# A change to a kernel

A Trainium2 kernel in Tile. Each change is traced through the code before it is run; then its result is given, and at the end why.

## The inputs

From the reference program:

~~~python
D_MODEL = 1024
BATCH = 1
SEQ = 512
DEPTH = 1
D_MIX = D_MODEL
D_CONV = 512
N_CONV_GROUPS = 8
CONV_WIDTH = 3
N_HEADS = 8
HEAD_DIM = 64
D_ATTN = N_HEADS * HEAD_DIM
D_IN = 3 * D_CONV + 3 * D_ATTN
MOBA_BLOCK = 256
MOBA_TOPK = 3
Q_CHUNK = 64
N_GROUPS = 4
EXPERTS_PER_GROUP = 8
N_EXPERTS = N_GROUPS * EXPERTS_PER_GROUP
TOP_K_INNER = 2
D_EXPERT = 512
DISPATCH_BLOCK = 256
PLE_DIM = 256
LN_EPS = 1e-5
DEEPNORM_ALPHA = (2 * DEPTH) ** 0.25
DEEPNORM_BETA = (8 * DEPTH) ** -0.25
kernel_name = "hymba_conv_moba_hmoe_deepnorm"
_drawn_inputs = setup_inputs
def setup_inputs(seed: int = 0) -> dict:
    key = jax.random.key(seed)
    ks = jax.random.split(key, 20)
    f32 = jnp.float32
    nrm = lambda k, shape, sc: jax.random.normal(k, shape, f32) * sc
    L = DEPTH
    return {
        "x": nrm(ks[0], (BATCH, SEQ, D_MODEL), 1.0),
        "p": nrm(ks[1], (DEPTH, BATCH, SEQ, PLE_DIM), 1.0),
        "w_in": nrm(ks[2], (L, D_MODEL, D_IN), D_MODEL ** -0.5),
        "w_conv": nrm(ks[3], (L, CONV_WIDTH, D_CONV), CONV_WIDTH ** -0.5),
        "w_out": nrm(ks[4], (L, D_MIX, D_MODEL), D_MIX ** -0.5 * DEEPNORM_BETA),
        "ln1_g": 1.0 + nrm(ks[5], (L, D_MODEL), 0.02),
        "ln1_b": nrm(ks[6], (L, D_MODEL), 0.02),
        "w_router_g": nrm(ks[7], (L, D_MODEL, N_GROUPS), D_MODEL ** -0.5),
        "b_router_g": nrm(ks[8], (L, N_GROUPS), 0.01),
        "w_router_e": nrm(ks[9], (L, D_MODEL, N_EXPERTS), D_MODEL ** -0.5),
        "b_router_e": nrm(ks[10], (L, N_EXPERTS), 0.01),
        "w_gate": nrm(ks[11], (L, N_EXPERTS, D_MODEL, D_EXPERT), D_MODEL ** -0.5),
        "w_up": nrm(ks[12], (L, N_EXPERTS, D_MODEL, D_EXPERT), D_MODEL ** -0.5),
        "w_down": nrm(ks[13], (L, N_EXPERTS, D_EXPERT, D_MODEL), D_EXPERT ** -0.5 * DEEPNORM_BETA),
        "w_ple_gate": nrm(ks[14], (L, D_MODEL, D_MODEL), D_MODEL ** -0.5),
        "w_ple_proj": nrm(ks[15], (L, PLE_DIM, D_MODEL), PLE_DIM ** -0.5 * DEEPNORM_BETA),
        "ln2_g": 1.0 + nrm(ks[16], (L, D_MODEL), 0.02),
        "ln2_b": nrm(ks[17], (L, D_MODEL), 0.02),
    }
def setup_inputs(seed=0):
    import zlib
    import numpy as np
    out = dict(_drawn_inputs(seed))
    spreads = {}
    factors = {'b_router_g': 21.743, 'b_router_e': 8.0, 'ln2_g': 8.181, 'ln2_b': 8.22}
    for name, (base, spread) in spreads.items():
        noise = np.random.default_rng([zlib.crc32(name.encode()), seed]).standard_normal(out[name].shape)
        drawn = base * np.exp(spread * noise) if base else spread * noise
        out[name] = __import__('jax').numpy.asarray(drawn.astype(out[name].dtype))
    for name, factor in factors.items():
        out[name] = (out[name] * factor).astype(out[name].dtype)
    return out
~~~

## The kernel

This version passes the check below.

~~~python
from collections import deque
from contextlib import ExitStack
import concourse.bass as bass
import concourse.tile as tile
from concourse import mybir
from concourse._compat import with_exitstack
F32 = mybir.dt.float32
F32R = mybir.dt.float32r
BF16 = mybir.dt.bfloat16
I32 = mybir.dt.int32
U32 = mybir.dt.uint32
AF = mybir.ActivationFunctionType
ALU = mybir.AluOpType
AX = mybir.AxisListType
P = 128
T = 512
NT = T // P
D = 1024
KD = D // P
NH = 8
HD = 64
NE = 32
EPG = 8
FE = 512
CAP = 64
NBLK = T // CAP
GE = 4
NG = NE // GE
NP = NE // 2
NR = 8 + NE
ALPHA = 2.0 ** 0.25
EPS = 1e-5
NEG = -1.0e30
SEL = 1024.0
N_SLOTS = 23
PLE = {1: 3, 3: 2, 5: 2, 7: 2, 9: 2, 11: 2, 13: 2, 14: 1}
C_ID = 0
C_TRI = C_ID + P
C_MASK = C_TRI + P
C_IOTA = C_MASK + P
C_EIOTA = C_IOTA + CAP
C_GIOTA = C_EIOTA + NE
C_SMOD = C_GIOTA + NE
C_KEY = C_SMOD + 1
C_KE = C_KEY + (NBLK - 1) * NE
C_KO = C_KE + (NBLK - 1) * NE
C_END = C_KO + (NBLK - 1) * NE
class Big:
    def __init__(self, s, t):
        self.s, self.t = s, t
def quarter(t, i):
    return t[:, i * 512:(i + 1) * 512]
class Slots:
    def __init__(self, pool, n):
        self.pool, self.q, self.n = pool, deque(range(n)), 0
    def take(self, shape, dtype=F32):
        s = self.q.popleft()
        self.n += 1
        return Big(s, self.pool.tile(list(shape), dtype, tag=f"u{s}", name=f"big{self.n}"))
    def give(self, *bigs):
        for b in bigs:
            self.q.append(b.s)
    def left(self):
        return len(self.q)
@with_exitstack
def hybrid_moe_layer_kernel(ctx: ExitStack, tc: tile.TileContext, xT, xtok, pT, w_in, w_conv, w_out, ln1, w_r,
                            b_r, w_e, w_pg, w_pp, ln2, cst, out):
    nc = tc.nc
    ctx.enter_context(tc.manual_schedule())
    cpool = ctx.enter_context(tc.tile_pool(name="cpool", bufs=1))
    upool = ctx.enter_context(tc.tile_pool(name="upool", bufs=1))
    spool = ctx.enter_context(tc.tile_pool(name="spool", bufs=2))
    psum = ctx.enter_context(tc.tile_pool(name="psum", bufs=1, space=bass.MemoryType.PSUM))
    slots = Slots(upool, N_SLOTS)
    banks = {"mm": 2, "s": 3, "y": 2, "z": 1}
    def ps(tag):
        return psum.tile([P, 512], F32, tag=tag, name=f"ps_{tag}", bufs=banks[tag])
    def sm(name, shape, dtype=F32, bufs=2):
        return spool.tile(list(shape), dtype, tag=name, name=name, bufs=bufs)
    def split(hi, lo, raw):
        nc.scalar.copy(hi, raw)
        nc.vector.tensor_sub(lo, raw, hi.bitcast(F32))
    def mm3(o, ah, al, bh, bl, first, last):
        nc.tensor.matmul(o, ah, bh, start=first, stop=False)
        nc.tensor.matmul(o, ah, bl, start=False, stop=False)
        nc.tensor.matmul(o, al, bh, start=False, stop=last)
    queue = deque()
    loaded = {}
    closed = {("e", NP - 1, 9)}
    def pump(reserve, ahead=99):
        while queue and slots.left() > reserve and len(loaded) < ahead and queue[0][0] not in closed:
            key, src, shape = queue.popleft()
            b = slots.take(shape)
            if isinstance(src, list):
                for i, part in enumerate(src):
                    nc.sync.dma_start(b.t[:, i].rearrange("p (a n) -> p a n", a=2), part)
            else:
                nc.sync.dma_start(b.t[:, 0] if key == ("pt",) else b.t, src)
            loaded[key] = b
    wants, got = deque(), {}
    def claim(key, shape, dtype=F32):
        wants.append((key, shape, dtype))
    def serve(all_=True):
        while wants and slots.left():
            key, shape, dtype = wants.popleft()
            got[key] = slots.take(shape, dtype)
        if all_ and not wants:
            pump(0)
    def grab(key):
        if key not in got:
            serve(False)
        return got.pop(key)
    def need(key):
        while key not in loaded:
            pump(slots.left() - 1)
        return loaded.pop(key)
    cs = cpool.tile([P, C_END], F32, name="cs")
    wconv = cpool.tile([P, 4, 3], F32, name="wconv")
    wr = cpool.tile([P, KD, NR], F32, name="wr")
    br = cpool.tile([NR, 1], F32, name="br")
    ident = cs[:, C_ID:C_ID + P]
    iota = cs[:, C_IOTA:C_IOTA + CAP]
    eiota = cs[:, C_EIOTA:C_EIOTA + NE]
    giota = cs[:, C_GIOTA:C_GIOTA + NE]
    smod = cs[:, C_SMOD:C_SMOD + 1]
    identb = cpool.tile([P, P], BF16, name="identb")
    trib = cpool.tile([P, P], BF16, name="trib")
    maskb = cpool.tile([P, P], BF16, name="maskb")
    onesb = cpool.tile([P, P], BF16, name="onesb")
    lnc = cpool.tile([P, 2], F32, name="lnc")
    zerob = cpool.tile([P, P], BF16, name="zerob")
    nc.gpsimd.memset(onesb, 1.0)
    nc.gpsimd.memset(zerob, 0.0)
    nc.gpsimd.memset(lnc[:, 0:1], EPS)
    nc.gpsimd.memset(lnc[:, 1:2], -0.5)
    order = [6, 8, 10, 7, 9, 11, 0, 2, 4, 1, 3, 5]
    xr = [slots.take([P, 4, T]) for _ in range(2)]
    w0 = slots.take([P, KD, 256])
    first = [(0, 1), (1, 2), (2, 4), (4, 6), (6, 8)]
    for k, e in first:
        nc.sync.dma_start(xr[k // 4].t[:, k % 4:k % 4 + e - k], xT[:, k:e])
        nc.sync.dma_start(w0.t[:, k:e], w_in[order[0]][:, k:e])
    for c in order[1:]:
        queue.append((("w", c), w_in[c], [P, KD, 256]))
    pump(0, 2)
    nc.sync.dma_start(cs, cst)
    nc.sync.dma_start(wconv, w_conv)
    nc.sync.dma_start(wr, w_r)
    nc.sync.dma_start(br, b_r)
    for j in (2, 3):
        queue.append((("wo", j), w_out[j], [P, 2, D]))
    for j in range(2):
        queue.append((("x", j), xtok[j], [P, 2, D]))
    for j in (0, 1):
        queue.append((("wo", j), w_out[j], [P, 2, D]))
    queue.append((("ln1",), ln1.broadcast_to([P, 2 * D]), [P, 2 * D]))
    tasks = {}
    for n in sorted(PLE):
        t = sum(len(v) for v in tasks.values())
        tasks[n] = list(range(t, t + PLE[n]))
    for n in range(NP):
        if 0 in tasks.get(n, []):
            queue.append((("pt",), pT, [P, 2, 2, T]))
            queue.append((("pp",), w_pp, [P, 2, D]))
        for t in tasks.get(n, []):
            if t % NT == 0:
                queue.append((("pg", t // NT), w_pg[t // NT], [P, KD, 256]))
        for u in range(12):
            src = w_e[n, u]
            if n == NP - 1 and u >= 8:
                h, q = divmod(u - 8, 2)
                src = [w_e[n, 8 + 2 * q + i][:, :, h * 512:(h + 1) * 512] for i in range(2)]
            queue.append((("e", n, u), src, [P, 2, D]))
    queue.append((("ln2",), ln2.broadcast_to([P, 2 * D]), [P, 2 * D]))
    xh = [slots.take([P, 4, T], F32R) for _ in range(2)]
    xl = [slots.take([P, 4, T], F32R) for _ in range(2)]
    wh = slots.take([P, KD, 256], F32R)
    wl = slots.take([P, KD, 256], F32R)
    for k, e in first:
        a, b = k // 4, slice(k % 4, k % 4 + e - k)
        split(xh[a].t[:, b], xl[a].t[:, b], xr[a].t[:, b])
        split(wh.t[:, k:e], wl.t[:, k:e], w0.t[:, k:e])
    slots.give(*xr, w0)
    nc.gpsimd.tensor_copy(identb, ident)
    nc.gpsimd.tensor_copy(trib, cs[:, C_TRI:C_TRI + P])
    nc.gpsimd.tensor_copy(maskb, cs[:, C_MASK:C_MASK + P])
    heads = {}
    vt = slots.take([P, NT, FE])
    yah = slots.take([P, 4, T], F32R)
    yal = slots.take([P, 4, T], F32R)
    att = {}
    ybank = {}
    def head_tiles(half):
        u = [slots.take([P, 4 * T], F32R) for _ in range(3)]
        for h in range(4):
            heads[4 * half + h] = [quarter(u[i].t, h) for i in range(3)]
        heads[("u", half)] = u
    def put_q(hp, o):
        for h in range(2):
            r, z = slice(64 * h, 64 * h + 64), slice(64 - 64 * h, 128 - 64 * h)
            q = heads[2 * hp + h][0]
            nc.scalar.activation(q[r], o[r], AF.Copy, scale=HD ** -0.5)
            nc.vector.scalar_tensor_tensor(q[z], o[r], HD ** -0.5, q[r].bitcast(F32), op0=ALU.mult, op1=ALU.subtract)
    def put_k(hp, o):
        for h in range(2):
            r, z = slice(64 * h, 64 * h + 64), slice(64 - 64 * h, 128 - 64 * h)
            _, kh, kl = heads[2 * hp + h]
            nc.scalar.copy(kh[r], o[r])
            nc.scalar.copy(kh[z], o[r])
            nc.vector.tensor_sub(kl[r], o[r], kh[r].bitcast(F32))
            nc.vector.tensor_sub(kl[z], o[r], kh[r].bitcast(F32))
    def att_bufs(n):
        return [quarter(att[n].t, 2 * (n % 2) + h) for h in range(2)]
    def att_scores(n):
        hp, i = divmod(n, 4)
        ks, kn = (i + 1) * P, max(i + 1, 2) * P
        s = [ps("s") for _ in range(2)]
        for h in range(2):
            q, kh, kl = heads[2 * hp + h]
            nc.tensor.matmul(s[h][:, 0:kn], q[:, i * P:ks], kh[:, 0:kn], start=True, stop=False)
            nc.tensor.matmul(s[h][:, 0:kn], q[:, i * P:ks], kl[:, 0:kn], start=False, stop=False)
            nc.tensor.matmul(s[h][:, i * P:ks], identb, maskb, start=False, stop=True)
        nm, den, rden = sm("nm", [P, 2]), sm("den", [P, 2]), sm("rden", [P, 2])
        if n % 2 == 0:
            att[n] = att[n + 1] = slots.take([P, 4 * T])
        pr = att_bufs(n)
        for h in range(2):
            nc.vector.tensor_reduce(nm[:, h:h + 1], s[h][:, 0:ks], axis=AX.X, op=ALU.max, negate=True)
            nc.scalar.activation(pr[h][:, 0:ks], s[h][:, 0:ks], AF.Exp, bias=nm[:, h:h + 1],
                                 accum_out=den[:, h:h + 1])
        nc.vector.reciprocal(rden, den)
        for h in range(2):
            nc.gpsimd.tensor_scalar(pr[h][:, 0:ks], pr[h][:, 0:ks], rden[:, h:h + 1], None, op0=ALU.mult)
    def att_turn(n):
        i = n % 4
        for h, p in enumerate(att_bufs(n)):
            t = ps("y")
            for j in range(i + 1):
                nc.tensor.transpose(t[:, j * P:(j + 1) * P], p[:, j * P:(j + 1) * P], ident)
            (nc.scalar.copy if h else nc.vector.tensor_copy)(p[:, 0:(i + 1) * P], t[:, 0:(i + 1) * P])
    def att_values(n):
        hp, i = divmod(n, 4)
        pts = att_bufs(n)
        if i == 0:
            ybank[hp] = ps("z")
        y = ybank[hp]
        for j in range(i + 1):
            for h in range(2):
                c = (2 * hp + h) * HD
                nc.tensor.matmul(y[64 * h:64 * h + 64, i * P:(i + 1) * P], vt.t[:, j, c:c + HD],
                                 pts[h][:, j * P:(j + 1) * P], start=(j == 0), stop=(j == i))
        if n % 2:
            slots.give(att[n])
        if i == 3 and hp % 2:
            slots.give(*heads[("u", hp // 2)])
        if i == 3:
            nc.scalar.copy(yah.t[:, hp], y)
            nc.vector.tensor_sub(yal.t[:, hp], y, yah.t[:, hp].bitcast(F32))
    pos = [0, 0, 0]
    def att_step(limit):
        a, b, c = pos
        if a < limit:
            att_scores(a)
            pos[0] += 1
        if b < a - 1 or a == limit and b < a:
            att_turn(b)
            pos[1] += 1
        if c < b:
            att_values(c)
            pos[2] += 1
    ych = ycl = None
    held = {}
    done_units = 0
    def conv(m):
        bc, hps = held[m // 2], held.pop(("h", m))
        b, c = quarter(bc.t, m % 2), quarter(bc.t, 2 + m % 2)
        ub = held["u"].t
        u = ub[:, (m % 2) * 1024:(m % 2) * 1024 + T + 2]
        nc.gpsimd.memset(u[:, 0:2], 0.0)
        nc.vector.tensor_mul(u[:, 2:2 + T], c, hps)
        nc.vector.tensor_scalar(c, u[:, 0:T], wconv[:, m, 0:1], None, op0=ALU.mult)
        nc.vector.scalar_tensor_tensor(c, u[:, 1:1 + T], wconv[:, m, 1:2], c, op0=ALU.mult, op1=ALU.add)
        nc.vector.scalar_tensor_tensor(c, u[:, 2:2 + T], wconv[:, m, 2:3], c, op0=ALU.mult, op1=ALU.add)
        nc.vector.tensor_mul(c, c, b)
        split(ych.t[:, m], ycl.t[:, m], c)
        if m % 2:
            slots.give(held.pop(m // 2))
    ready = {0: (wh, wl)}
    woh, wol = {}, {}
    def load_wo(j):
        raw = need(("wo", j))
        woh[j], wol[j] = slots.take([P, 2, D], F32R), slots.take([P, 2, D], F32R)
        split(woh[j].t, wol[j].t, raw.t)
        slots.give(raw)
    def ready_chunk(ci):
        raw = need(("w", order[ci]))
        h, l = slots.take([P, KD, 256], F32R), slots.take([P, KD, 256], F32R)
        split(h.t, l.t, raw.t)
        slots.give(raw)
        ready[ci] = (h, l)
    for ci, c in enumerate(order):
        kind, half = "BChqkv"[c // 2], c % 2
        wh, wl = ready.pop(ci)
        if ci + 1 < len(order):
            ready_chunk(ci + 1)
        if ci >= len(order) - 2:
            load_wo(ci - len(order) + 4)
        if kind == "q":
            head_tiles(half)
        if kind == "B":
            if half == 0:
                ych = slots.take([P, 4, T], F32R)
                ycl = slots.take([P, 4, T], F32R)
                held["u"] = slots.take([P, 4 * T])
            held[half] = slots.take([P, 4 * T])
        pump(3, 2)
        if ci == 0:
            pair = [ps("mm") for _ in range(2)]
            for k in range(KD):
                a, b = k // 4, k % 4
                for m in range(2):
                    ws = slice(m * P, (m + 1) * P)
                    mm3(pair[m], wh.t[:, k, ws], wl.t[:, k, ws], xh[a].t[:, b], xl[a].t[:, b], k == 0, k == KD - 1)
            for m in range(2):
                put_q(m, pair[m])
        elif kind == "v":
            for tp in range(2):
                o = ps("mm")
                for s in range(2):
                    tt = 2 * tp + s
                    for k in range(KD):
                        a, b = k // 4, k % 4
                        ts = slice(tt * P, (tt + 1) * P)
                        mm3(o[:, s * 256:(s + 1) * 256], xh[a].t[:, b, ts], xl[a].t[:, b, ts], wh.t[:, k], wl.t[:, k],
                            k == 0, k == KD - 1)
                    att_step(done_units)
                nc.scalar.copy(vt.t[:, 2 * tp:2 * tp + 2, half * 256:(half + 1) * 256],
                               o.rearrange("p (a n) -> p a n", a=2))
            done_units += 8
        else:
            for m in range(2):
                o = ps("mm")
                for k in range(KD):
                    a, b = k // 4, k % 4
                    ws = slice(m * P, (m + 1) * P)
                    mm3(o, wh.t[:, k, ws], wl.t[:, k, ws], xh[a].t[:, b], xl[a].t[:, b], k == 0, k == KD - 1)
                    if k % 4 == 3:
                        att_step(done_units)
                if kind == "q":
                    put_q(2 * half + m, o)
                elif kind == "k":
                    put_k(2 * half + m, o)
                elif kind in "BC":
                    nc.scalar.copy(quarter(held[half].t, m + 2 * (kind == "C")), o)
                else:
                    held[("h", 2 * half + m)] = o
                    conv(2 * half + m)
        slots.give(wh, wl)
    while pos[2] < 16:
        att_step(16)
    slots.give(*xh, *xl, vt, held["u"])
    def project(tt, half, yh, yl, js):
        o = ps("mm")
        ts, cs_ = slice(tt * P, (tt + 1) * P), slice(half * 512, (half + 1) * 512)
        for k in range(4):
            j, r = js[k // 2], k % 2
            mm3(o, yh.t[:, k, ts], yl.t[:, k, ts], woh[j].t[:, r, cs_], wol[j].t[:, r, cs_], k == 0, k == 3)
        return o
    xres = [need(("x", j)) for j in range(2)]
    def row(tt, half=None):
        t = xres[tt // 2].t[:, tt % 2]
        return t if half is None else t[:, half * 512:(half + 1) * 512]
    for tt in range(NT):
        for half in range(2):
            o = project(tt, half, yah, yal, (2, 3))
            r = row(tt, half)
            nc.vector.scalar_tensor_tensor(r, r, ALPHA, o, op0=ALU.mult, op1=ALU.add)
        if tt == 0:
            load_wo(0)
            load_wo(1)
    slots.give(yah, yal, *(w[j] for j in (2, 3) for w in (woh, wol)))
    def norm(t, st, g, b):
        mv, rs = sm("mv", [P, 2]), sm("rs", [P, 1])
        nc.vector.bn_aggr(mv, st)
        nc.gpsimd.tensor_tensor(rs, mv[:, 1:2], lnc[:, 0:1], op=ALU.add)
        nc.gpsimd.tensor_tensor(rs, rs, lnc[:, 1:2], op=ALU.pow)
        nc.vector.scalar_tensor_tensor(t, t, mv[:, 0:1], g, op0=ALU.subtract, op1=ALU.mult)
        nc.vector.scalar_tensor_tensor(t, t, rs, b, op0=ALU.mult, op1=ALU.add)
    x1h = [slots.take([P, 2, D], F32R) for _ in range(2)]
    x1l = [slots.take([P, 2, D], F32R) for _ in range(2)]
    x1T = [slots.take([P, KD, 2 * P]) for _ in range(2)]
    ln1t = need(("ln1",))
    rm = cpool.tile([P, NT, NE], F32, name="rm")
    rmb = cpool.tile([P, NT, NE], BF16, name="rmb")
    mb = cpool.tile([P, NT, NE], BF16, name="mb")
    wtok = cpool.tile([P, NT, NE], F32, name="wtok")
    def mix_row(tt):
        st = sm("st", [P, 2, 6])
        for half in range(2):
            o = project(tt, half, ych, ycl, (0, 1))
            r = row(tt, half)
            nc.vector.tensor_add(r, r, o)
            nc.vector.bn_stats(st[:, half], r)
        norm(row(tt), st, ln1t.t[:, 0:D], ln1t.t[:, D:2 * D])
    def turn_row(tt):
        t = row(tt)
        for q in range(2):
            o = ps("y")
            for k in range(4):
                c = 4 * q + k
                nc.tensor.transpose(o[:, k * P:(k + 1) * P], t[:, c * P:(c + 1) * P], ident)
            (nc.vector.tensor_copy if tt == NT - 1 and q else nc.scalar.copy)(
                x1T[tt // 2].t[:, 4 * q:4 * q + 4, (tt % 2) * P:(tt % 2 + 1) * P], o.rearrange("p (k n) -> p k n", k=4))
        h, l = x1h[tt // 2].t[:, tt % 2], x1l[tt // 2].t[:, tt % 2]
        nc.scalar.copy(h, t)
        nc.gpsimd.tensor_sub(l, t, h.bitcast(F32))
        if tt % 2:
            slots.give(xres[tt // 2])
    def logits(tt):
        o = ps("z")
        for k in range(KD):
            nc.tensor.matmul(o[0:NR, 0:P], wr[:, k], x1T[tt // 2].t[:, k, (tt % 2) * P:(tt % 2 + 1) * P],
                             start=(k == 0), stop=(k == KD - 1))
        lt = sm("lt", [NR, P])
        nc.scalar.activation(lt, o[0:NR, 0:P], AF.Identity, bias=br)
        o = ps("s")
        nc.tensor.transpose(o[:, 0:NR], lt, ident[0:NR, 0:NR])
        return o
    wsp = cpool.tile([P, NT, NE, 2], F32R, name="wsp")
    lgs = cpool.tile([P, NT, 4], F32, name="lgs")
    gtop = cpool.tile([P, NT, 8], F32, name="gtop")
    etop = cpool.tile([P, NT, 8], F32, name="etop")
    jf = cpool.tile([P, NT, 2], F32, name="jf")
    m1 = cpool.tile([P, NT, NE], F32, name="m1")
    def route(tt, o):
        i8, gf, le, j8 = sm("i8", [P, 8], U32), sm("gf", [P, 1]), sm("le", [P, NE]), sm("j8", [P, 8], U32)
        nc.vector.max(gtop[:, tt], o[:, 0:8])
        nc.vector.max_index(i8, gtop[:, tt], o[:, 0:8])
        nc.vector.tensor_copy(gf, i8[:, 0:1])
        nc.vector.tensor_scalar(le, giota, gf, NEG, op0=ALU.not_equal, op1=ALU.mult)
        nc.vector.tensor_add(le, le, o[:, 8:NR])
        nc.vector.max(etop[:, tt], le)
        nc.vector.max_index(j8, etop[:, tt], le)
        nc.vector.tensor_copy(jf[:, tt], j8[:, 0:2])
        nc.vector.tensor_scalar(m1[:, tt], eiota, jf[:, tt, 0:1], None, op0=ALU.is_equal)
        nc.vector.scalar_tensor_tensor(mb[:, tt], eiota, jf[:, tt, 1:2], m1[:, tt], op0=ALU.is_equal, op1=ALU.add)
        nc.vector.tensor_copy(lgs[:, tt], o[:, 0:4])
    def token_weights():
        eg, sg, dl = sm("eg", [P, NT, 4], bufs=1), sm("sg", [P, NT], bufs=1), sm("dl", [P, NT], bufs=1)
        nc.vector.tensor_sub(eg, lgs, gtop[:, :, 0:1].to_broadcast([P, NT, 4]))
        nc.vector.tensor_sub(dl, etop[:, :, 1], etop[:, :, 0])
        nc.scalar.activation(eg, eg, AF.Exp)
        nc.scalar.activation(dl, dl, AF.Exp)
        w2 = sm("w2", [P, 2, NT], bufs=1)
        nc.vector.tensor_reduce(sg, eg, axis=AX.X, op=ALU.add)
        nc.vector.scalar_tensor_tensor(sg, dl, 1.0, sg, op0=ALU.add, op1=ALU.mult)
        nc.vector.reciprocal(w2[:, 0], sg)
        nc.vector.tensor_mul(w2[:, 1], w2[:, 0], dl)
        nc.vector.tensor_sub(wtok, mb, m1)
        nc.vector.tensor_mul(wtok, wtok, w2[:, 1, :, None].to_broadcast([P, NT, NE]))
        nc.vector.tensor_mul(m1, m1, w2[:, 0, :, None].to_broadcast([P, NT, NE]))
        nc.vector.tensor_add(wtok, wtok, m1)
        nc.vector.tensor_copy(wsp[:, :, :, 0], wtok)
        nc.vector.tensor_sub(wsp[:, :, :, 1], wtok, wsp[:, :, :, 0].bitcast(F32))
    def rank(tt):
        r = ps("s")
        nc.tensor.matmul(r[:, 0:NE], trib, mb[:, tt], start=True, stop=(tt == 0))
        for t2 in range(tt):
            nc.tensor.matmul(r[:, 0:NE], onesb, mb[:, t2], start=False, stop=(t2 == tt - 1))
        nc.vector.scalar_tensor_tensor(rm[:, tt], mb[:, tt], SEL, r[:, 0:NE], op0=ALU.mult, op1=ALU.add)
        nc.vector.tensor_scalar(rmb[:, tt], rm[:, tt], -SEL, None, op0=ALU.add)
    ple = {}
    def halve(hi, lo, n):
        a = 2 * D // n
        f = lambda t: t.rearrange("p a b -> p (a b)") if len(t.shape) == 3 else t
        hi, lo = f(hi), f(lo)
        for i in range(n):
            c = slice(i * a, (i + 1) * a)
            nc.scalar.copy(hi[:, c], lo[:, c])
            nc.vector.tensor_sub(lo[:, c].bitcast(F32R), lo[:, c], hi[:, c].bitcast(F32))
            yield
    def ple_task(n):
        c, tt = divmod(n, NT)
        if n == 0:
            ple["pt"], ple["pp"] = need(("pt",)), need(("pp",))
        if tt == 0:
            ple["pg"] = need(("pg", c))
        cc = slice(c * 256, (c + 1) * 256)
        o = ps("s")
        for k in range(KD):
            nc.tensor.matmul(o[:, 0:256], x1T[tt // 2].t[:, k, (tt % 2) * P:(tt % 2 + 1) * P], ple["pg"].t[:, k],
                             start=(k == 0), stop=(k == KD - 1))
            if k % 2:
                yield 0.9
        for k in range(2):
            nc.tensor.matmul(o[:, 256:512], ple["pt"].t[:, 0, k, tt * P:(tt + 1) * P], ple["pp"].t[:, k, cc],
                             start=(k == 0), stop=(k == 1))
        if tt == 3:
            slots.give(ple["pg"])
            if c == 3:
                slots.give(ple["pt"], ple["pp"], *x1T)
        s = sm("ps", [P, 256])
        nc.scalar.activation(s, o[:, 0:256], AF.Sigmoid)
        nc.vector.tensor_mul(s, s, o[:, 256:512])
        r = row(tt)[:, cc]
        nc.gpsimd.tensor_tensor(r, r, s, op=ALU.add)
        yield 0.9
    def gather_piece(xe, pt, k, n):
        o = ps("s")
        for i, (tt, src) in enumerate((tt, s) for tt in range(NT) for s in (x1h, x1l)):
            nc.tensor.matmul(o[:, 0:n], src[tt // 2].t[:, tt % 2, k * P:(k + 1) * P], pt[:, tt],
                             start=(i == 0), stop=(i == 2 * NT - 1))
        (nc.scalar.copy if k % 2 else nc.vector.tensor_copy)(xe[:, k], o[:, 0:n])
    def slot_weights(ws, sel, wcol, n):
        o = ps("z")
        for tt in range(NT):
            nc.tensor.matmul(o[0:n * CAP, 0:2 * n], sel(tt), wcol(tt), start=(tt == 0), stop=(tt == NT - 1))
        for i in range(n):
            r = slice(i * CAP, (i + 1) * CAP)
            nc.vector.tensor_reduce(ws[r, 0:1], o[r, 2 * i:2 * i + 2], axis=AX.X, op=ALU.add)
    pts, xe, wsl = {}, {}, {}
    def select(g, tts=range(NT)):
        if tts[0] == 0:
            xe[g] = grab(("xe", g)) if g else slots.take([P, KD, GE, CAP])
            wsl[g] = [sm("wsl", [P, 1], bufs=6) for _ in range(2)]
            if g % 2 == 0:
                pts[g // 2] = grab(("pts", g)) if g else slots.take([P, NT, 2 * GE, CAP], F32R)
        b = pts[g // 2]
        hs = slice((g % 2) * GE, (g % 2 + 1) * GE)
        for tt in tts:
            nc.vector.tensor_tensor(b.t[:, tt, hs], iota[:, None, :].to_broadcast([P, GE, CAP]),
                                    rm[:, tt, g * GE:(g + 1) * GE, None].to_broadcast([P, GE, CAP]), op=ALU.is_equal)
    def group_weights(g, q):
        b = pts[g // 2]
        r, c = (g % 2) * GE + 2 * q, g * GE + 2 * q
        slot_weights(wsl[g][q], lambda tt: b.t[:, tt, r:r + 2].rearrange("p e s -> p (e s)"),
                     lambda tt: wsp[:, tt, c:c + 2].rearrange("p e h -> p (e h)"), 2)
    def gather_first(tts, banks4=None):
        n = GE * CAP
        o = banks4
        if o is None:
            o = [ps("mm") for _ in range(2)] + [ps("y") for _ in range(2)]
            for b in o:
                nc.tensor.matmul(b, zerob, onesb[:, 0:1].to_broadcast([P, 512]), start=True, stop=False)
        for k in range(KD):
            d = o[k // 2][:, (k % 2) * n:(k % 2 + 1) * n]
            for tt in tts:
                pt = pts[0].t[:, tt, 0:GE].rearrange("p e s -> p (e s)")
                for s in (x1h, x1l):
                    nc.tensor.matmul(d, s[tt // 2].t[:, tt % 2, k * P:(k + 1) * P], pt,
                                     start=False, stop=(k % 2 == 1 and tt == NT - 1 and s is x1l))
            if k % 2 and tts[-1] == NT - 1:
                (nc.scalar.copy if k % 4 == 3 else nc.vector.tensor_copy)(
                    xe[0].t[:, k - 1:k + 1].rearrange("p k e s -> p (k e s)"), o[k // 2])
        return o
    def gather_group(g):
        b = pts[g // 2]
        hs = (g % 2) * GE
        for k in range(KD):
            gather_piece(xe[g].t.rearrange("p k e s -> p k (e s)"),
                         b.t[:, :, hs:hs + GE].rearrange("p t e s -> p t (e s)"), k, GE * CAP)
            if k % 4 == 3:
                group_weights(g, k // 4)
            if k == KD - 1 and g % 2:
                slots.give(pts.pop(g // 2))
            yield 0.9
    def step(gen, n):
        for _ in range(n):
            next(gen, None)
    def first_weights():
        for q in range(2):
            group_weights(0, q)
            yield 0.9
    for tt in range(3):
        mix_row(tt)
    turn_row(0)
    lg = [logits(0)]
    route(0, lg[0])
    mix_row(3)
    slots.give(ych, ycl, ln1t, *(w[j] for j in (0, 1) for w in (woh, wol)))
    for tt in (1, 2):
        turn_row(tt)
        lg.append(logits(tt))
        route(tt, lg[tt])
    pump(2)
    turn_row(3)
    lg.append(logits(3))
    for tt in range(3):
        rank(tt)
    select(0, (0, 1, 2))
    route(3, lg[3])
    first = gather_first((0, 1, 2))
    rank(3)
    select(0, (3,))
    pump(0)
    gather_first((3,), first)
    token_weights()
    def place(t, cols, n):
        o = ps("s")
        m = n * CAP
        for tt in range(NT):
            for i in range(n):
                nc.tensor.matmul(o[i * CAP:(i + 1) * CAP, tt * P:(tt + 1) * P],
                                 cols(tt)[:, i:i + 1].to_broadcast([P, CAP]), identb, start=True, stop=True)
        nc.vector.tensor_scalar(t[0:m], o[0:m], smod[0:m], None, op0=ALU.is_equal)
    def gate_up(o, k, xs, ws):
        for a in range(2):
            for i, (x, w) in enumerate(zip(xs, ws)):
                nc.tensor.matmul(o[a][i * CAP:(i + 1) * CAP], x, w[:, a * FE:(a + 1) * FE],
                                 start=(k == 0), stop=(k == KD - 1))
    def swiglu(h, o, ws, n):
        m = n * CAP
        nc.scalar.activation(h[0:m], o[0][0:m], AF.Sigmoid)
        nc.vector.tensor_mul(h[0:m], h[0:m], o[0][0:m])
        nc.vector.scalar_tensor_tensor(h[0:m], h[0:m], ws[0:m, 0:1], o[1][0:m], op0=ALU.mult, op1=ALU.mult)
    def turn_hidden(h, n):
        m = n * CAP
        o = ps("z")
        for f in range(4):
            nc.tensor.transpose(o[:, f * m:(f + 1) * m], h[0:m, f * P:(f + 1) * P], ident[0:m, 0:m])
        ht = sm("ht", [P, 4, P], bufs=1)
        nc.scalar.copy(ht[:, :, 0:m], o[:, 0:4 * m].rearrange("p (f n) -> p f n", f=4))
        return ht
    def down(o, f, ht, ws):
        for h in range(2):
            for i, w in enumerate(ws):
                r = slice(i * CAP, (i + 1) * CAP)
                nc.tensor.matmul(o[h][r], ht[:, f, r], w[:, h * 512:(h + 1) * 512], start=(f == 0), stop=(f == 3))
    def split_out(y, o, n, hs=(0, 1)):
        m = n * CAP
        for h in hs:
            yh, yl = quarter(y, 2 * h), quarter(y, 2 * h + 1)
            nc.scalar.copy(yh[0:m], o[h][0:m])
            nc.vector.tensor_sub(yl[0:m], o[h][0:m], yh[0:m].bitcast(F32))
    def scatter(tt, h, pt, y, n, first=False):
        m = n * CAP
        o = ps("s")
        for i in range(2):
            nc.tensor.matmul(o, pt[0:m, tt * P:(tt + 1) * P], quarter(y, 2 * h + i)[0:m], start=(i == 0), stop=(i == 1))
        r = row(tt, h)
        if first:
            hs = slice(h * 512, (h + 1) * 512)
            nc.vector.scalar_tensor_tensor(r, x1h[tt // 2].t[:, tt % 2, hs].bitcast(F32), ALPHA, o, op0=ALU.mult,
                                           op1=ALU.add)
            nc.vector.scalar_tensor_tensor(r, x1l[tt // 2].t[:, tt % 2, hs].bitcast(F32), ALPHA, r, op0=ALU.mult,
                                           op1=ALU.add)
        else:
            nc.vector.tensor_add(r, r, o)
    keys = cpool.tile([P, NBLK - 1, NE], F32, name="keys")
    nxi = cpool.tile([P, 1], I32, name="nxi")
    def count_blocks():
        cnt = ps("z")
        for tt in range(NT):
            nc.tensor.matmul(cnt[:, 0:NE], onesb, mb[:, tt], start=(tt == 0), stop=(tt == NT - 1))
        for b in range(1, NBLK):
            nc.vector.tensor_scalar(keys[:, b - 1], cnt[:, 0:NE], float(CAP * b), None, op0=ALU.is_gt)
        nx = sm("nx", [P, 1])
        nc.vector.tensor_reduce(nx, keys, axis=AX.XY, op=ALU.add)
        nc.vector.tensor_copy(nxi, nx)
    def overflow():
        nv = nc.values_load(nxi[0:1, 0:1], min_val=0, max_val=2 * T // CAP - 1)
        with tc.If(nv > 0):
            kv = cs[:, C_KEY:C_KEY + (NBLK - 1) * NE].rearrange("p (b e) -> p b e", e=NE)
            ke = cs[:, C_KE:C_KE + (NBLK - 1) * NE].rearrange("p (b e) -> p b e", e=NE)
            ko = cs[:, C_KO:C_KO + (NBLK - 1) * NE].rearrange("p (b e) -> p b e", e=NE)
            nc.vector.tensor_mul(keys, keys, kv)
            own = list(slots.q)
            ws, xeb, wb, yb, tb = own[0:2], own[2], own[3], own[4], own[5]
            with tc.For_i(0, nv) as _:
                tab = upool.tile([P, 4 * T], F32, tag=f"u{tb}", name="tab")
                top = sm("top", [P, 1])
                hv = quarter(tab, 0)[:, 0:(NBLK - 1) * NE].rearrange("p (b e) -> p b e", e=NE)
                tv = quarter(tab, 1)[:, 0:(NBLK - 1) * NE].rearrange("p (b e) -> p b e", e=NE)
                nc.vector.tensor_reduce(top, keys, axis=AX.XY, op=ALU.max)
                nc.vector.tensor_scalar(hv, keys, top, None, op0=ALU.is_equal)
                ef, of, ei = sm("ef", [P, 1]), sm("of", [P, 1]), sm("ei", [P, 1], I32)
                nc.vector.tensor_mul(tv, hv, ke)
                nc.vector.tensor_reduce(ef, tv, axis=AX.XY, op=ALU.add)
                nc.vector.tensor_mul(tv, hv, ko)
                nc.vector.tensor_reduce(of, tv, axis=AX.XY, op=ALU.add)
                nc.vector.tensor_mul(tv, hv, keys)
                nc.vector.tensor_sub(keys, keys, tv)
                nc.vector.tensor_copy(ei, ef)
                pi = sm("pi", [P, 2], I32)
                nc.vector.tensor_scalar(pi[:, 1:2], ei, 1, None, op0=ALU.bitwise_and)
                nc.vector.tensor_scalar(pi[:, 0:1], ei, 1, None, op0=ALU.logical_shift_right)
                pv = nc.values_load(pi[0:1, 0:1], min_val=0, max_val=NP - 1)
                sv = nc.values_load(pi[0:1, 1:2], min_val=0, max_val=1)
                one, io = sm("one", [P, NE]), sm("io", [P, CAP])
                nc.vector.tensor_scalar(one, eiota, ef, None, op0=ALU.is_equal)
                nc.vector.tensor_scalar(io, iota, of, None, op0=ALU.add)
                tm = quarter(tab, 2)[:, 0:NT * NE].rearrange("p (t e) -> p t e", t=NT)
                rc, wc, rcb = sm("rc", [P, NT]), sm("wc", [P, NT]), sm("rcb", [P, NT], BF16)
                wc2 = sm("wc2", [P, NT, 2], F32R)
                bone = one[:, None, :].to_broadcast([P, NT, NE])
                nc.vector.tensor_mul(tm, rm, bone)
                nc.vector.tensor_reduce(rc, tm, axis=AX.X, op=ALU.add)
                nc.vector.tensor_mul(tm, wtok, bone)
                nc.vector.tensor_reduce(wc, tm, axis=AX.X, op=ALU.add)
                nc.vector.tensor_copy(wc2[:, :, 0], wc)
                nc.vector.tensor_sub(wc2[:, :, 1], wc, wc2[:, :, 0].bitcast(F32))
                nc.vector.tensor_scalar(rcb, rc, of, -SEL, op0=ALU.subtract, op1=ALU.add)
                work = upool.tile([P, 4 * T], F32R, tag=f"u{wb}", name="work")
                se = quarter(work, 0)[:, 0:NT * CAP].rearrange("p (t s) -> p t s", t=NT)
                nc.vector.tensor_tensor(se, io[:, None, :].to_broadcast([P, NT, CAP]),
                                        rc[:, :, None].to_broadcast([P, NT, CAP]), op=ALU.is_equal)
                xo = upool.tile([P, KD, CAP], F32, tag=f"u{xeb}", name="xo")
                for k in range(KD):
                    gather_piece(xo, se, k, CAP)
                wso = sm("wso", [P, 1])
                slot_weights(wso, lambda tt: se[:, tt], lambda tt: wc2[:, tt], 1)
                pt = quarter(work, 1)
                place(pt, lambda tt: rcb[:, tt:tt + 1], 1)
                o = [ps("mm") for _ in range(2)]
                for u in range(4):
                    t = upool.tile([P, 2, D], F32, tag=f"u{ws[u % 2]}", name="wo")
                    for r in range(2):
                        nc.sync.dma_start(t[:, r], w_e[bass.ds(pv, 1), 2 * u + r, :, bass.ds(sv, 1)].rearrange("o p a d -> p (o a d)"))
                    for r in range(2):
                        gate_up(o, 2 * u + r, [xo[:, 2 * u + r]], [t[:, r]])
                h = quarter(tab, 3)
                swiglu(h, o, wso, 1)
                ht = turn_hidden(h, 1)
                o = [ps("y") for _ in range(2)]
                for u in range(2):
                    t = upool.tile([P, 2, D], F32, tag=f"u{ws[u % 2]}", name="wo")
                    for r in range(2):
                        nc.sync.dma_start(t[:, r], w_e[bass.ds(pv, 1), 8 + 2 * u + r, :, bass.ds(sv, 1)].rearrange("o p a d -> p (o a d)"))
                    for r in range(2):
                        down(o, 2 * u + r, ht, [t[:, r]])
                y = upool.tile([P, 4 * T], F32R, tag=f"u{yb}", name="yo")
                split_out(y, o, 1)
                for tt in range(NT):
                    for half in range(2):
                        scatter(tt, half, pt, y, 1)
    fills, spare = deque(), [0.0]
    def add(cost, gen, front=False):
        (fills.appendleft if front else fills.append)((cost, gen))
    def fill(share):
        spare[0] += share * sum(c for c, _ in fills)
        while fills and spare[0] > 0:
            c, gen = fills[0]
            try:
                d = next(gen)
                spare[0] -= d
                fills[0] = (max(c - d, 0.01), gen)
            except StopIteration:
                fills.popleft()
        spare[0] = min(spare[0], 1.0)
    def drain():
        while fills:
            for _ in fills.popleft()[1]:
                pass
    chores = deque()
    def chore():
        while chores:
            try:
                return next(chores[0])
            except StopIteration:
                chores.popleft()
    places = {}
    def place_pair(n):
        places[n] = t = sm("pt", [P, T], F32R, bufs=1)
        place(t, lambda tt: rmb[:, tt, 2 * n:2 * n + 2], 2)
        yield 0.3
    def scatter_pair(n, y, *bufs):
        pt = places.pop(n)
        for tt in range(NT):
            for h in range(2):
                if n == 0 and h == 0 and tt % 2 == 0:
                    xres[tt // 2] = grab(("acc", tt // 2))
                scatter(tt, h, pt, y, 2, n == 0)
                if (tt, h) == (NT - 1, 1):
                    slots.give(*bufs)
                yield 0.45
    WEIGHTS = [1.3] * 4 + [2.4, 0.9] + [0.9] * 3
    scat = None
    for n in range(NP):
        g, r = divmod(n, 2)
        o = [ps("mm") for _ in range(2)]
        point = [0]
        def pace():
            fill(WEIGHTS[point[0]] / sum(WEIGHTS[point[0]:]))
            point[0] += 1
        if n == 2:
            count_blocks()
        if n == NP - 1:
            overflow()
            closed.clear()
            pump(0)
        if n == 0:
            add(1.8, first_weights())
        if scat is not None:
            add(3.6, scat)
        add(0.3, place_pair(n))
        ahead = r == 0 and g + 1 < NG
        if ahead:
            claim(("xe", g + 1), [P, KD, GE, CAP])
            if g % 2:
                claim(("pts", g + 1), [P, NT, 2 * GE, CAP], F32R)
        for t in tasks.get(n, []):
            add(4.4, ple_task(t))
        for k in range(KD):
            b = need(("e", n, k))
            gate_up(o, k, [xe[g].t[:, k, 2 * r + i] for i in range(2)], [b.t[:, i] for i in range(2)])
            slots.give(b)
            serve()
            if k == 1 and ahead:
                select(g + 1)
                add(7.7, gather_group(g + 1))
            if k > 2:
                chore()
            if k % 2:
                pace()
        h = sm("hw", [P, FE], bufs=1)
        swiglu(h, o, wsl[g][r], 2)
        pace()
        ht = turn_hidden(h, 2)
        pace()
        if n == NP - 1:
            drain()
            break
        o = [ps("y") for _ in range(2)]
        if n == 0:
            for j in range(2):
                claim(("acc", j), [P, 2, D])
        for f in range(4):
            b = need(("e", n, 8 + f))
            down(o, f, ht, [b.t[:, i] for i in range(2)])
            slots.give(b)
            if f == 3:
                claim("y", [P, 4 * T], F32R)
            serve()
            chore()
            if f < 3:
                pace()
        y = grab("y")
        split_out(y.t, o, 2)
        scat = scatter_pair(n, y.t, y)
        while chores:
            chore()
        if r == 1:
            drain()
            slots.give(xe.pop(g))
    n, o, y = NP - 1, [ps("y") for _ in range(2)], slots.take([P, 4 * T], F32R)
    pt = places.pop(n)
    st = [sm(f"st{tt}", [P, 2, 6], bufs=1) for tt in range(NT)]
    def collect(h, tt):
        scatter(tt, h, pt, y.t, 2)
        nc.vector.bn_stats(st[tt][:, h], row(tt, h))
    for h in range(2):
        for q in range(2):
            b = need(("e", n, 8 + 2 * h + q))
            for f in range(2):
                for i in range(2):
                    r = slice(i * CAP, (i + 1) * CAP)
                    nc.tensor.matmul(o[h][r], ht[:, 2 * q + f, r], b.t[:, f, i * 512:(i + 1) * 512],
                                     start=(q + f == 0), stop=(q + f == 2))
            pump(0)
            if h and not q:
                for tt in range(NT):
                    collect(0, tt)
        split_out(y.t, o, 2, (h,))
    ln2t = need(("ln2",))
    g2, b2 = ln2t.t[:, 0:D], ln2t.t[:, D:2 * D]
    def finish(tt):
        t = row(tt)
        nc.vector.tensor_mul(t, t, g2)
        if tt < NT - 1:
            nc.gpsimd.tensor_tensor(t, t, b2, op=ALU.add)
            nc.sync.dma_start(out[tt * P:(tt + 1) * P], t)
        else:
            for h in range(2):
                c = slice(h * 512, (h + 1) * 512)
                nc.vector.tensor_add(t[:, c], t[:, c], b2[:, c])
                nc.sync.dma_start(out[tt * P:(tt + 1) * P, c], t[:, c])
    for tt in range(NT):
        collect(1, tt)
        mv, rs, nb = sm("mv", [P, 2]), sm("rs", [P, 1]), sm("nb", [P, 1])
        nc.vector.bn_aggr(mv, st[tt])
        nc.gpsimd.tensor_tensor(rs, mv[:, 1:2], lnc[:, 0:1], op=ALU.add)
        nc.gpsimd.tensor_tensor(rs, rs, lnc[:, 1:2], op=ALU.pow)
        nc.gpsimd.tensor_tensor(nb, mv[:, 0:1], rs, op=ALU.mult)
        if tt:
            finish(tt - 1)
        nc.vector.tensor_scalar(nb, nb, -1.0, None, op0=ALU.mult)
        nc.scalar.activation(row(tt), row(tt), AF.Identity, bias=nb, scale=rs)
    finish(NT - 1)
def _constants(np):
    c = np.zeros((P, C_END), np.float32)
    c[:, C_ID:C_ID + P] = np.eye(P)
    c[:, C_TRI:C_TRI + P] = np.triu(np.ones((P, P)), 1)
    c[:, C_MASK:C_MASK + P] = np.triu(np.ones((P, P)), 1) * NEG
    c[:, C_IOTA:C_IOTA + CAP] = np.arange(CAP) + SEL
    c[:, C_EIOTA:C_EIOTA + NE] = np.arange(NE)
    c[:, C_GIOTA:C_GIOTA + NE] = np.arange(NE) // EPG
    c[:, C_SMOD] = np.arange(P) % CAP
    n = (NBLK - 1) * NE
    c[:, C_KEY:C_KEY + n] = n - np.arange(n)
    c[:, C_KE:C_KE + n] = np.arange(n) % NE
    c[:, C_KO:C_KO + n] = (np.arange(n) // NE + 1) * CAP
    return c
def _layout(np, inputs):
    a = {k: np.asarray(v) for k, v in inputs.items()}
    def rows(m):
        return m.reshape(m.shape[0] // P, P, *m.shape[1:]).swapaxes(0, 1)
    x = a["x"][0]
    wg, wu, wd = a["w_gate"][0], a["w_up"][0], a["w_down"][0]
    gu = np.concatenate([wg, wu], axis=-1).reshape(NP, 2, KD, P, 2 * FE)
    dn = wd.reshape(NP, 2, FE // P, P, D)
    w_e = np.concatenate([gu, dn], axis=2).transpose(0, 2, 3, 1, 4)
    cols = lambda m: rows(m).reshape(P, m.shape[0] // P, -1, 256).transpose(2, 0, 1, 3)
    return {
        "xT": rows(np.ascontiguousarray(x.T)),
        "xtok": x.reshape(2, 2, P, D).swapaxes(1, 2),
        "pT": rows(np.ascontiguousarray(a["p"][0, 0].T)),
        "w_in": cols(a["w_in"][0]),
        "w_conv": rows(np.ascontiguousarray(a["w_conv"][0].T)),
        "w_out": a["w_out"][0].reshape(4, 2, P, D).swapaxes(1, 2),
        "ln1": np.concatenate([a["ln1_g"], a["ln1_b"]], axis=-1),
        "w_r": rows(np.concatenate([a["w_router_g"][0], np.zeros((D, 4), np.float32), a["w_router_e"][0]], axis=-1)),
        "b_r": np.concatenate([a["b_router_g"], np.full((1, 4), NEG, np.float32), a["b_router_e"]], axis=-1).T,
        "w_e": w_e,
        "w_pg": cols(a["w_ple_gate"][0]),
        "w_pp": rows(a["w_ple_proj"][0]),
        "ln2": np.concatenate([a["ln2_g"], a["ln2_b"]], axis=-1),
        "cst": _constants(np),
    }
def kernel(**inputs):
    import numpy as _np
    import concourse.bacc as _bacc
    import concourse.tile as _tile
    from concourse import mybir as _mybir
    from concourse.bass_utils import run_bass_kernel_spmd as _run
    nc = _bacc.Bacc("TRN2", target_bir_lowering=False, num_devices=1)
    arrays, args = {}, []
    for name, a in _layout(_np, inputs).items():
        a = _np.ascontiguousarray(a)
        arrays[f"in_{name}_dram"] = a
        args.append(nc.dram_tensor(f"in_{name}_dram", a.shape, _mybir.dt.from_np(a.dtype), kind="ExternalInput").ap())
    o = nc.dram_tensor("out_0_dram", (T, D), F32, kind="ExternalOutput").ap()
    with _tile.TileContext(nc) as tc:
        hybrid_moe_layer_kernel(tc, *args, o)
    r = _run(nc, [arrays], core_ids=[0])
    return r.results[0]["out_0_dram"].reshape(1, T, D)
~~~

## The check

Each version is built for the chip and then run in the instruction-level simulator with its race detector on. The run must end, and the outputs must be finite and agree with the reference within bounds. A version can fail by a data race, a semaphore race, a deadlock, NaN or inf, wrong values, a read of memory that it has not written, or a refusal by the build. The simulator fills memory that was never written with NaN and refuses most reads of bytes that still belong to an earlier tile. Tile gives a tile its slot at its first write; tiles of one tag take their slots in the order in which the code first writes them, while other ready work may be reordered; a deadlock over slots is found when the kernel is built.

## Change 1, to the kernel above

~~~diff
--- before.py
+++ after.py
@@ -33,7 +33,7 @@
 NEG = -1.0e30
 SEL = 1024.0
 N_SLOTS = 23
-PLE = {1: 3, 3: 2, 5: 2, 7: 2, 9: 2, 11: 2, 13: 2, 14: 1}
+PLE_EARLY, PLE = 2, {1: 2, 3: 2, 5: 2, 7: 2, 9: 2, 11: 2, 13: 2}
 C_ID = 0
 C_TRI = C_ID + P
 C_MASK = C_TRI + P
@@ -127,12 +127,13 @@
     trib = cpool.tile([P, P], BF16, name="trib")
     maskb = cpool.tile([P, P], BF16, name="maskb")
     onesb = cpool.tile([P, P], BF16, name="onesb")
-    lnc = cpool.tile([P, 2], F32, name="lnc")
+    lnc = cpool.tile([P, 3], F32, name="lnc")
     zerob = cpool.tile([P, P], BF16, name="zerob")
     nc.gpsimd.memset(onesb, 1.0)
     nc.gpsimd.memset(zerob, 0.0)
     nc.gpsimd.memset(lnc[:, 0:1], EPS)
     nc.gpsimd.memset(lnc[:, 1:2], -0.5)
+    nc.gpsimd.memset(lnc[:, 2:3], -1.0)
     order = [6, 8, 10, 7, 9, 11, 0, 2, 4, 1, 3, 5]
     xr = [slots.take([P, 4, T]) for _ in range(2)]
     w0 = slots.take([P, KD, 256])
@@ -156,13 +157,13 @@
     queue.append((("ln1",), ln1.broadcast_to([P, 2 * D]), [P, 2 * D]))
     tasks = {}
     for n in sorted(PLE):
-        t = sum(len(v) for v in tasks.values())
+        t = PLE_EARLY + sum(len(v) for v in tasks.values())
         tasks[n] = list(range(t, t + PLE[n]))
     for n in range(NP):
-        if 0 in tasks.get(n, []):
+        if n == 0:
             queue.append((("pt",), pT, [P, 2, 2, T]))
             queue.append((("pp",), w_pp, [P, 2, D]))
-        for t in tasks.get(n, []):
+        for t in range(PLE_EARLY) if n == 0 else tasks.get(n, []):
             if t % NT == 0:
                 queue.append((("pg", t // NT), w_pg[t // NT], [P, KD, 256]))
         for u in range(12):
@@ -451,6 +452,7 @@
         nc.vector.tensor_sub(dl, etop[:, :, 1], etop[:, :, 0])
         nc.scalar.activation(eg, eg, AF.Exp)
         nc.scalar.activation(dl, dl, AF.Exp)
+        yield
         w2 = sm("w2", [P, 2, NT], bufs=1)
         nc.vector.tensor_reduce(sg, eg, axis=AX.X, op=ALU.add)
         nc.vector.scalar_tensor_tensor(sg, dl, 1.0, sg, op0=ALU.add, op1=ALU.mult)
@@ -462,6 +464,7 @@
         nc.vector.tensor_add(wtok, wtok, m1)
         nc.vector.tensor_copy(wsp[:, :, :, 0], wtok)
         nc.vector.tensor_sub(wsp[:, :, :, 1], wtok, wsp[:, :, :, 0].bitcast(F32))
+        yield
     def rank(tt):
         r = ps("s")
         nc.tensor.matmul(r[:, 0:NE], trib, mb[:, tt], start=True, stop=(tt == 0))
@@ -499,12 +502,14 @@
             slots.give(ple["pg"])
             if c == 3:
                 slots.give(ple["pt"], ple["pp"], *x1T)
+        yield 0.4
         s = sm("ps", [P, 256])
         nc.scalar.activation(s, o[:, 0:256], AF.Sigmoid)
         nc.vector.tensor_mul(s, s, o[:, 256:512])
+        yield 0.01
         r = row(tt)[:, cc]
         nc.gpsimd.tensor_tensor(r, r, s, op=ALU.add)
-        yield 0.9
+        yield 0.01
     def gather_piece(xe, pt, k, n):
         o = ps("s")
         for i, (tt, src) in enumerate((tt, s) for tt in range(NT) for s in (x1h, x1l)):
@@ -567,6 +572,9 @@
     def step(gen, n):
         for _ in range(n):
             next(gen, None)
+    def until(gen, n):
+        for _ in range(n):
+            yield next(gen)
     def first_weights():
         for q in range(2):
             group_weights(0, q)
@@ -578,23 +586,31 @@
     route(0, lg[0])
     mix_row(3)
     slots.give(ych, ycl, ln1t, *(w[j] for j in (0, 1) for w in (woh, wol)))
+    early = [ple_task(t) for t in range(PLE_EARLY)]
     for tt in (1, 2):
         turn_row(tt)
         lg.append(logits(tt))
         route(tt, lg[tt])
     pump(2)
+    step(early[0], 2)
     turn_row(3)
+    step(early[0], 2)
     lg.append(logits(3))
     for tt in range(3):
         rank(tt)
     select(0, (0, 1, 2))
     route(3, lg[3])
+    step(early[0], 1)
     first = gather_first((0, 1, 2))
     rank(3)
     select(0, (3,))
+    weights = token_weights()
+    next(weights)
     pump(0)
+    step(early[1], 2)
     gather_first((3,), first)
-    token_weights()
+    next(weights)
+    step(early[0], 1)
     def place(t, cols, n):
         o = ps("s")
         m = n * CAP
@@ -790,8 +806,12 @@
             pump(0)
         if n == 0:
             add(1.8, first_weights())
+            add(2.2, until(early[1], 4))
         if scat is not None:
             add(3.6, scat)
+        if n == 1:
+            for e in early:
+                add(0.01, e)
         add(0.3, place_pair(n))
         ahead = r == 0 and g + 1 < NG
         if ahead:
@@ -863,6 +883,17 @@
         split_out(y.t, o, 2, (h,))
     ln2t = need(("ln2",))
     g2, b2 = ln2t.t[:, 0:D], ln2t.t[:, D:2 * D]
+    zs = {}
+    def stats(tt):
+        collect(1, tt)
+        mv = sm("mv", [P, 2])
+        rs, nb = zs[tt] = sm("rs", [P, 1]), sm("nb", [P, 1])
+        nc.vector.bn_aggr(mv, st[tt])
+        nc.gpsimd.tensor_tensor(rs, mv[:, 1:2], lnc[:, 0:1], op=ALU.add)
+        nc.gpsimd.tensor_tensor(rs, rs, lnc[:, 1:2], op=ALU.pow)
+        nc.gpsimd.tensor_tensor(nb, mv[:, 0:1], lnc[:, 2:3], op=ALU.mult)
+        nc.gpsimd.tensor_tensor(nb, nb, rs, op=ALU.mult)
+        nc.scalar.activation(row(tt), row(tt), AF.Identity, bias=nb, scale=rs)
     def finish(tt):
         t = row(tt)
         nc.vector.tensor_mul(t, t, g2)
@@ -874,18 +905,12 @@
                 c = slice(h * 512, (h + 1) * 512)
                 nc.vector.tensor_add(t[:, c], t[:, c], b2[:, c])
                 nc.sync.dma_start(out[tt * P:(tt + 1) * P, c], t[:, c])
+    stats(0)
+    stats(1)
     for tt in range(NT):
-        collect(1, tt)
-        mv, rs, nb = sm("mv", [P, 2]), sm("rs", [P, 1]), sm("nb", [P, 1])
-        nc.vector.bn_aggr(mv, st[tt])
-        nc.gpsimd.tensor_tensor(rs, mv[:, 1:2], lnc[:, 0:1], op=ALU.add)
-        nc.gpsimd.tensor_tensor(rs, rs, lnc[:, 1:2], op=ALU.pow)
-        nc.gpsimd.tensor_tensor(nb, mv[:, 0:1], rs, op=ALU.mult)
-        if tt:
-            finish(tt - 1)
-        nc.vector.tensor_scalar(nb, nb, -1.0, None, op0=ALU.mult)
-        nc.scalar.activation(row(tt), row(tt), AF.Identity, bias=nb, scale=rs)
-    finish(NT - 1)
+        if tt + 2 < NT:
+            stats(tt + 2)
+        finish(tt)
 def _constants(np):
     c = np.zeros((P, C_END), np.float32)
     c[:, C_ID:C_ID + P] = np.eye(P)
~~~

### Trace

1. The diff, hunk by hunk.
 - `PLE_EARLY, PLE = 2, {...}`: 2 early tasks plus 7×2 scheduled ones.
 - `lnc` grows from [P,2] to [P,3], and column 2 is memset to -1.0.
 - Queue building: `pt`, `pp` and `pg 0` now precede the expert-0 loads; task numbers start at 2.
 - `token_weights` becomes a generator with two yields.
 - `ple_task` gains a yield before the sigmoid and one before the add into `row(tt)`.
 - `until` is added.
 - The routing phase runs slices of `early[0]` and `early[1]`, touching PSUM tag `s` (3 banks), the `ps` tile (2 buffers) and big slots.
 - The expert loop adds `until(early[1], 4)` at n=0 and both remainders at n=1.
 - The tail gains `stats`, running two rows ahead, with `mv`, `rs` and `nb` (2 buffers each).

2. Task coverage. 2 + 7·2 = 16 = 4 column chunks × 4 row tiles. Tasks are n=1: 2,3; n=3: 4,5; n=5: 6,7; then on to n=13: 14,15. `t % NT == 0` falls at 0 (n=0), 4 (n=3), 8 (n=7) and 12 (n=11), so each `pg` is queued ahead of the experts of the pair that first uses it. `need(("e", n, 0))` pops everything ahead of it, so `pg` is loaded by then. Every later task runs in order through FIFO `fills`; `ple["pg"]` is replaced at t=4, after t=3 has read it. Closed.

3. Big slots at the first early step: could `need(("pt",))` reach an empty deque? Before `pump(2)`, live tiles are `x1h` 2, `x1l` 2, `x1T` 2 and `xres[1]` 1; `xres[0]` was given in `turn_row(1)`, and `ych`, `ycl`, `ln1t` and four `wo` tiles were given too. That is 7 live and 16 free. `pump(2)` loads 14: `pt`, `pp`, `pg0`, `e(0,0)` to `e(0,10)`. All three needs hit `loaded`. `turn_row(3)` gives one (3 left), `select(0, (0, 1, 2))` takes `xe` and `pts` (1 left), and `pump(0)` takes `e(0,11)`: 6 + 2 + 15 = 23. The old order loaded the same 15 items (twelve experts, `pt`, `pp`, `pg0`), so the set is equal. No empty take.

4. Generator counts. `ple_task` yields at k=1,3,5,7, after the `pp` matmuls, after the multiply and after the add: 7.
 - `early[0]` gets 2+2+1+1 = 6 and stops just before `r = row(tt)[:, cc]`.
 - `early[1]` gets 2, then `until` takes 4, which is also 6. `until` never meets an exhausted generator, so no StopIteration escapes inside it.
 - `weights` gets two `next` calls: the first ends after the two exponentials, the second at the closing yield, after `wsp` is written. Both are complete.

5. Does either early task read unwritten bytes? Task 0 reads `x1T[0].t[:, k, 0:128]`, written by `turn_row(0)`; task 1 reads columns 128:256, written by `turn_row(1)`. Both turns precede the steps. `pT` fills `t[:, 0]` and the matmul reads `[:, 0, k, ...]`. `ple["pt"]`, `ple["pp"]` and `ple["pg"]` are set by task 0 before task 1. The `ps` tile halves are written in full by the sigmoid. Closed.

6. PSUM tag `s`, the tightest resource. After `route(2)` no `s` tile is live.
 - `early[0]` opens bank A.
 - `logits(3)` takes B and holds it until `route(3)`.
 - `rank(0)`, `rank(1)` and `rank(2)` need one bank each in turn; C is freed after each rank's vector read.

 Would strict rotation force `rank(1)` onto A, whose release comes later? In the old code `lg[3]` likewise lived across three ranks; rotation would have put `rank(2)` on its bank ahead of `route(3)` in the Vector order, a cycle the accepted build did not have. Slots therefore come from the free set, and C serves all three. Then `route(3)` frees B, `rank(3)` uses one and `early[1]` takes one: at most A, the rank bank and one more. `gather_first` uses `mm` and `y`. At n=0, the fills before the end of `until` newly take only `z`; `early[1]` goes on in the `s` bank it already holds. No wait points forward in program order.

7. Accumulation in the shared bank. The `pp` group's start matmul clears bits over the whole bank, which the Trainium skill's page on PSUM states for the 2 KiB bank on the written quadrants. The first group, columns 0:256, has finished by then. Suspending in between leaves its bank open, but interleaved ranks, logits and gathers write other banks. The data of 0:256 stays, since only bits are cleared. Closed.

8. The `ps` SBUF tiles. Task 0's `s` is written before the expert loop and task 1's at n=0; both live until n=1. That fills the two buffers. The next writer is task 2, added after both remainders in `fills`. FIFO order means the GpSimd adds come first. No cycle.

9. Which buffer receives the early add? At n=1 the order is `scat` for pair 0, then `early[0]`, `early[1]`, `place_pair(1)` and the tasks. `scatter_pair(0)` grabs the two `acc` tiles and writes every row with `first=True`. The remainders resume only after it is exhausted, and `row(tt)` is evaluated after resumption, so the sum lands in the new accumulator and is not overwritten. Had `row` been evaluated earlier it would name the old `xres`; the line placement rules that out.

10. Expert-0 weights. First pace at n=0, k=1: fills sum 1.8+2.2+0.3+7.7 = 12, times 1.3/11.2 ≈ 1.39. Two `first_weights` slices of 0.9 run (1.39, 0.49, then negative), before `swiglu` reads `wsl[0][0]`. `wsp` was completed by the second `next(weights)`. `place_pair(0)` remains ahead of `scat` in the FIFO, and the ninth pace's share is 1. Closed.

11. Overflow slots at n=15: `own[5]` needs six free. Live: `x1h` and `x1l` 4, accumulators 2, `xe[7]` 1, `y` of pair 14 1, and loaded `e(15,0..8)` 9: 17, leaving 6. PLE tiles and `x1T` are returned by n=13's drain, earlier than before. Holds.

12. The tail. `rs, nb = zs[tt] = ...` binds both names. `stats(2)` reuses row 0's `rs` and `nb` only after activation 0, which is issued earlier; `finish` reads neither. `nb` is mean × -1 × rs, the former value. All operands of the GpSimd multiplies lie in SBUF, and `lnc[:, 2:3]` is memset near the start. Each in-place step stays on its own partitions. Vector order is collect 0, 1, 2, finish 0, collect 3, finish 1 and so on; `finish(0)` waits for an activation and for the `ln2` load, both issued earlier. Each row's `collect(0, tt)` precedes its `collect(1, tt)`. No fault.

13. Weighing. No step leaves a live fault. The riskiest new access is the long-lived `s` bank of `early[0]` across three ranks with `lg[3]` also held; three banks drawn from a free set cover it. The delayed row add is closed by the FIFO behind `scat`. The residue of doubt is slot behaviour in the builder. The forecast is a pass.

Verdict before the run: it passes the check (chance of passing: 92 in 100).

### Result

The version passed the check.

## Why change 1 passed

A near version deadlocked:

~~~text
DeadlockException: Deadlock detected!
Tile big101_2048 (needed by I-2049, InstTensorTensor from kernel.py::536) is waiting for a slot of tag 'u3' of pool 'upool' (bufs=1); all of that tag's slots are held by big69_1420.
Tile big104_2194 (needed by I-2195, InstDMACopy from kernel.py::98) is waiting for a slot of tag 'u16' of pool 'upool' (bufs=1); all of that tag's slots are held by big90_1974.
If the tiles on a line above must be live at the same time, raise bufs= for their tag or give some of them another tag.
  line 967, in kernel: with _tile.TileContext(nc) as tc:
~~~

From that version to this one:

~~~diff
--- before.py
+++ after.py
@@ -808,9 +808,9 @@
             add(1.8, first_weights())
             add(2.2, until(early[1], 4))
+        if scat is not None:
+            add(3.6, scat)
         if n == 1:
             for e in early:
                 add(0.01, e)
-        if scat is not None:
-            add(3.6, scat)
         add(0.3, place_pair(n))
         ahead = r == 0 and g + 1 < NG
~~~

The change could most easily have broken at the deferred `r = row(tt)[:, cc]` of the two early tasks. It runs only on resumption at n=1, and `add(3.6, scat)` stands ahead of `add(0.01, e)`. In the FIFO `fills`, `scatter_pair(0)` therefore runs first, executes `xres[tt // 2] = grab(("acc", tt // 2))`, and `row` then names the new accumulator.

The near version adds `early` before `scat`. `row(0)` and `row(1)` then still name the old `xres[0]`, already given back in `turn_row(1)`. The late add becomes one of that tile's accesses and holds its slot until n=1.

By recount, 16 slots are free after `turn_row(2)` and `xres[0]`'s is the last of them. `pump(2)` takes 14, `xe[0]` one, and `pts[0]` that one. So big101 is likely `pts[0]`, first written by `select`'s `tensor_tensor`, and big69 the old `xres[0]`. The add stands behind expert-0 work that needs `pts[0]`, so the cycle closes. On the same numbering big90 is likely `e(0,1)`, whose slot the load of `e(1,0)` (big104) wants: the same stall seen further on.

The message fits this rule, though it does not state it: a slot of a one-buffer tag stays held until its tile's last access.

On a chip. No chip run of this version is shown, and a pass in the simulator leaves that open.

The trace in hindsight. The forecast was right. Step 9 decided it: it put `scat` before both remainders and noted that an earlier evaluation "would name the old `xres`". It did not say that this ends in a slot deadlock, though step 3's count of 16 free slots leads there. Step 13 ranked the `s` bank above this as riskiest; the near version's run points to the add's order instead. Step 6 rested on an inference about free-set slot choice, and step 13 left the builder's slot behaviour open; the pass settles both for this build.

To carry over. When a generator's tail is deferred past a rebinding of the tile it looks up, check which tile the name holds at resumption. If it is one whose slot was already handed on, check whether the new holder is needed before the tail can run.
